# A change to a kernel

A Trainium2 kernel in Tile for eight cores. Each change is traced through the code before it is run; then its result is given, and at the end why.

## The inputs

From the reference program:

~~~python
D_MODEL = 1024
BATCH = 1
SEQ = 1024
DEPTH = 1
CHUNK = 64
N_META = 16
EPS = 1e-6
POOL_GROUPS = 4
POOL_WINDOWS = (2, 4, 8, 16)
POOL_WIDTH = D_MODEL // 4
POOL_GDIM = POOL_WIDTH // POOL_GROUPS
CONV_WIDTH = D_MODEL // 4
CONV_KSIZE = 31
FOX_HEADS = 8
FOX_HEAD_DIM = 64
FOX_WIDTH = FOX_HEADS * FOX_HEAD_DIM
Q_BLOCK = 128
N_BRANCH = 3
IN_SPLITS = (POOL_WIDTH, CONV_WIDTH, CONV_WIDTH, FOX_WIDTH, FOX_WIDTH, FOX_WIDTH, FOX_HEADS, N_BRANCH * D_MODEL)
N_IN = sum(IN_SPLITS)
N_GROUPS = 4
EXPERTS_PER_GROUP = 4
N_EXPERTS = N_GROUPS * EXPERTS_PER_GROUP
TOP_K = 2
EXPERT_HIDDEN = D_MODEL // 4
kernel_name = "hybrid_pool_conv_fox_hmoe_meta"
_drawn_inputs = setup_float32
def setup_float32(seed: int = 0) -> dict:
    key = jax.random.key(0)
    ks = jax.random.split(key, 32)
    f32 = jnp.float32
    nrm = lambda k, shape, s: (jax.random.normal(k, shape, f32) * s).astype(f32)
    D = D_MODEL
    return {
        "x": nrm(ks[0], (BATCH, SEQ, D), 1.0),
        "meta": nrm(ks[1], (N_META, D), 1.0),
        "norm1_g": 1.0 + nrm(ks[2], (DEPTH, D), 0.02),
        "w_in": nrm(ks[3], (DEPTH, D, N_IN), D ** -0.5),
        "b_forget": jax.random.uniform(ks[4], (DEPTH, FOX_HEADS), f32, 1.0, 6.0),
        "pool_w": nrm(ks[5], (DEPTH, POOL_GROUPS, POOL_GDIM, POOL_GDIM), POOL_GDIM ** -0.5),
        "pool_b": nrm(ks[6], (DEPTH, POOL_GROUPS, POOL_GDIM), 0.01),
        "pool_scale": 1.0 + nrm(ks[7], (DEPTH, POOL_WIDTH), 0.1),
        "conv_w": nrm(ks[8], (DEPTH, CONV_KSIZE, CONV_WIDTH), CONV_KSIZE ** -0.5),
        "conv_b": nrm(ks[9], (DEPTH, CONV_WIDTH), 0.01),
        "conv_ln_g": 1.0 + nrm(ks[10], (DEPTH, CONV_WIDTH), 0.02),
        "conv_ln_b": nrm(ks[11], (DEPTH, CONV_WIDTH), 0.01),
        "w_out_a": nrm(ks[12], (DEPTH, POOL_WIDTH, D), POOL_WIDTH ** -0.5),
        "w_out_b": nrm(ks[13], (DEPTH, CONV_WIDTH, D), CONV_WIDTH ** -0.5),
        "w_out_c": nrm(ks[14], (DEPTH, FOX_WIDTH, D), FOX_WIDTH ** -0.5),
        "w_o": nrm(ks[15], (DEPTH, D, D), D ** -0.5),
        "norm2_g": 1.0 + nrm(ks[16], (DEPTH, D), 0.02),
        "router_g": nrm(ks[17], (DEPTH, D, N_GROUPS), D ** -0.5),
        "router_g_b": nrm(ks[18], (DEPTH, N_GROUPS), 0.01),
        "router_e": nrm(ks[19], (DEPTH, D, N_EXPERTS), D ** -0.5),
        "router_e_b": nrm(ks[20], (DEPTH, N_EXPERTS), 0.01),
        "exp_w1": nrm(ks[21], (DEPTH, N_EXPERTS, D, EXPERT_HIDDEN), D ** -0.5),
        "exp_w3": nrm(ks[22], (DEPTH, N_EXPERTS, D, EXPERT_HIDDEN), D ** -0.5),
        "exp_w2": nrm(ks[23], (DEPTH, N_EXPERTS, EXPERT_HIDDEN, D), EXPERT_HIDDEN ** -0.5),
        "final_g": 1.0 + nrm(ks[24], (D,), 0.02),
    }
def setup_float32(seed=0):
    import zlib
    import numpy as np
    out = dict(_drawn_inputs(seed))
    spreads = {}
    factors = {'norm1_g': 2.754,
     'pool_b': 23.799,
     'conv_b': 5.543,
     'conv_ln_g': 16.46,
     'conv_ln_b': 32.451,
     'router_g_b': 20.557,
     'router_e_b': 43.311,
     'final_g': 8.083,
     'norm2_g': 6.217}
    for name, (base, spread) in spreads.items():
        noise = np.random.default_rng([zlib.crc32(name.encode()), seed]).standard_normal(out[name].shape)
        drawn = base * np.exp(spread * noise) if base else spread * noise
        out[name] = __import__('jax').numpy.asarray(drawn.astype(out[name].dtype))
    for name, factor in factors.items():
        out[name] = (out[name] * factor).astype(out[name].dtype)
    return out
def setup_inputs():
    return {k: jnp.asarray(v).astype(jnp.bfloat16) for k, v in setup_float32(0).items()}
~~~

## The kernel

This version passes the check below. Parts that the changes do not touch are left out, as marked.

~~~python
import numpy as np
import concourse.bass as bass
import concourse.tile as tile
from concourse import mybir
from concourse.libnrt import PhysicalAddress, get_dma_mask_from_physical, logical_to_physical_core_id
F32 = mybir.dt.float32
BF = mybir.dt.bfloat16
HF = mybir.dt.float16
ALU = mybir.AluOpType
ACT = mybir.ActivationFunctionType
AX = mybir.AxisListType
GROUPS = [list(range(8))]
EPS = 1e-6
CAP = 64
LIM = CAP
NEG = -1e30
def input_shard_spec():
    return {}
def kernel(tc, ins, outs):
    nc = tc.nc
    out = outs[0]
    from contextlib import ExitStack
    with ExitStack() as es:
        P = es.enter_context(tc.sbuf_pool(name="sb", bufs=1))
        PR = es.enter_context(tc.sbuf_pool(name="rot", bufs=2))
# ... lines 26 to 28 left out
        def T(shape, dt, name, tag=None):
            return P.tile(shape, dt, name=name, tag=tag or name)
        def A2(dt=F32):
            n = 1024 if dt == F32 else 2048
            return psA.tile([128, n], dt, name="pa", tag="pa")
        def B1(dt=F32):
            n = 512 if dt == F32 else 1024
            return psB.tile([128, n], dt, name="pb", tag="pb")
        def C1(dt=F32):
            n = 512 if dt == F32 else 1024
            return psC.tile([128, n], dt, name="pc", tag="pc")
        mm = nc.tensor.matmul
        V, S, G = nc.vector, nc.scalar, nc.gpsimd
# ... lines 42 to 44 left out
        id_f = T([128, 128], F32, "id_f")
        id_b = T([128, 128], BF, "id_b")
# ... lines 47 to 62 left out
        G.affine_select(out=id_f[:], in_=ones_f[:], pattern=[[-1, 128]], compare_op=ALU.is_equal, fill=0.0, base=0, channel_multiplier=1)
        V.tensor_copy(id_b[:], id_f[:])
        V.tensor_copy(id_h[:], id_f[:])
        SYNC = mybir.DependencyInfo(mybir.DependencyClass.Sync, mybir.DependencyReason.DATA)
        chain = []
        def load(dst, src, depth=2):
            d = nc.sync.dma_start(out=dst, in_=src)
            if len(chain) >= depth:
                tc.add_manual_dep(d.ins, chain[-depth].ins.name, SYNC, reason="paced loads")
            chain.append(d)
            return d
        x_all = T([128, 8, 1024], BF, "x_all", "w_o")
        x_own = T([128, 1024], BF, "x_own")
        x_hal = T([32, 1024], BF, "x_hal")
        x_meta = T([16, 1024], BF, "x_meta")
        hm_src = T([32, 1024], BF, "hm_src")
        hmask = T([32, 2], F32, "hmask")
# ... lines 80 to 92 left out
        S.dma_start(out=stage1[:], in_=ins["norm1_g"][0].rearrange("(c p) -> c p", p=128))
        S.dma_start(out=x_meta[:], in_=ins["meta"][:, :])
        for q in range(3):
            nc.sync.dma_start(out=w_own[:, :, q * 64:(q + 1) * 64], in_=wi[:, :, bass.ds(pid * 64 + 768 + q * 512, 64)])
        with nc.allow_non_contiguous_dma(reason="one forget column"):
# ... lines 98 to 124 left out
        load(w_oa, ins["w_out_a"][0].rearrange("(k p) n -> p k n", p=128))
        load(w_ob, ins["w_out_b"][0].rearrange("(k p) n -> p k n", p=128))
        load(w_oc[:], ins["w_out_c"][0].rearrange("(k p) n -> p k n", p=128))
        wov = ins["w_o"][0].rearrange("(k p) n -> p k n", p=128)
        load(w_o[:, 0:4], wov[:, 0:4])
        load(w_o[:, 4:8], wov[:, 4:8])
        load(g2bc[:], ins["norm2_g"][0].partition_broadcast(128))
        e13 = T([128, 2, 2, 8, 256], BF, "e13", "w_g0")
        e1, e3 = e13[:, 0], e13[:, 1]
        e2 = T([128, 2, 2, 1024], BF, "e2", "w_oab")
        for e in range(2):
            load(e1[:, e], ins["exp_w1"][0, bass.ds(pid + 8 * e, 1)].rearrange("a (k p) n -> p (a k) n", p=128))
            load(e3[:, e], ins["exp_w3"][0, bass.ds(pid + 8 * e, 1)].rearrange("a (k p) n -> p (a k) n", p=128))
        for e in range(2):
            load(e2[:, e], ins["exp_w2"][0, bass.ds(pid + 8 * e, 1)].rearrange("a (k p) n -> p (a k) n", p=128))
        fgbc = T([128, 1024], BF, "fgbc", "wos")
        load(fgbc[:], ins["final_g"][:].partition_broadcast(128))
        G.affine_select(out=tri[:], in_=ones_f[:], pattern=[[1, 128]], compare_op=ALU.is_ge, fill=0.0, base=0, channel_multiplier=-1)
        G.affine_select(out=cmask[:], in_=cmask[:], pattern=[[-1, 128]], compare_op=ALU.is_ge, fill=NEG, base=0, channel_multiplier=1)
        G.affine_select(out=cmaskT[:], in_=cmaskT[:], pattern=[[1, 128]], compare_op=ALU.is_ge, fill=NEG, base=0, channel_multiplier=-1)
        G.iota(iota[:], pattern=[[1, CAP]], base=128, channel_multiplier=0, allow_small_or_imprecise_dtypes=True)
        V.tensor_tensor(out=stri[:], in0=tri[:], in1=id_f[:], op=ALU.subtract)
        pwarm = A2()
        for i in range(6):
            mm(pwarm[:, 0:128], id_f[:], id_f[:], start=True, stop=True, skip_group_check=True)
        def warm(n):
            for _ in range(n):
                mm(pwarm[:, 512:1024], id_b[:], id_b[:].unsqueeze(1).to_broadcast([128, 4, 128]), start=True, stop=True, skip_group_check=True)
        def rsqrt(dst, src, n, scale, w=1):
            t = P.tile([128, w], F32, name="rs_t%d" % rsqrt.k)
            rsqrt.k += 1
            V.tensor_scalar(out=t[0:n], in0=src, scalar1=scale, scalar2=EPS, op0=ALU.mult, op1=ALU.add)
            G.tensor_tensor(out=dst, in0=t[0:n], in1=mhalf[0:n, 0:w], op=ALU.pow)
        rsqrt.k = 0
        vecT = T([128, 128], F32, "vecT")
        pv = B1(BF)
        nc.tensor.transpose(pv[:, 0:8], stage1[:], id_b[0:8, 0:8])
        g1T = T([128, 8], F32, "g1T")
        V.tensor_copy(g1T[:], pv[:, 0:8])
        def vec(nme, i):
            if nme == "norm1_g":
                return g1T[:, i:i + 1]
            k = rows[nme] + i
            return vecT[:, k:k + 1]
        wq = T([128, 8, 194], HF, "wq")
        wl = T([128, 8, 128], HF, "wl")
        wt32 = T([128, 8, 193], F32, "wt32", "t1")
        g1b = g1T[:].unsqueeze(2)
        xT = T([128, 8, 1040], BF, "xT")
        junk = T([128, 1024], BF, "junk")
        junk2 = T([128, 1024], BF, "junk2")
        ss = T([128, 12], F32, "ss")
        V.memset(ss[:, 8:9], 1.0)
        rstd_a = T([128, 9], F32, "rstd_a")
        qT = T([97, 1024], HF, "qT")
        kT = T([97, 1040], HF, "kT")
        V.memset(qT[64:96, :], 8.0)
        V.memset(kT[64:96, :], 0.0)
        V.memset(kT[96:97, :], 8.0)
        vt = T([128, 9, 66], HF, "vt")
        V.memset(vt[:, :, 64:66], 1.0)
        rep = T([128, 1040], F32, "rep")
# ... lines 187 to 192 left out
        def xpose(s):
            px = C1(BF) if s % 2 else B1(BF)
            pxv = px[:].rearrange("p (k t) -> p k t", k=8)
            for k in range(8):
                nc.tensor.transpose(pxv[:, k, :], x_all[:, s, k * 128:(k + 1) * 128], id_b[:])
            V.tensor_copy(xT[:, :, s * 128:(s + 1) * 128], pxv)
        def square(s, e):
            if e is S:
                S.activation(junk[:], x_all[:, s, :], ACT.Square, accum_out=ss[:, s:s + 1])
            else:
                e.scalar_tensor_tensor(out=junk2[:], in0=x_all[:, s, :], scalar=1.0, in1=x_all[:, s, :], op0=ALU.mult, op1=ALU.mult,
                                       accum_out=ss[:, s:s + 1])
        pqks = {}
        reps = {}
        def qk_mm(h, c0, c1, i_):
            n = c1 - c0
            if i_ == 0:
                pqks[h] = A2()
            for k in range(8):
                mm(pqks[h][:, 0:n], (wq, wl)[i_][:, k, 0:128], xT[:, k, c0:c1], start=(i_ == 0 and k == 0), stop=(i_ == 1 and k == 7))
        rstd_b = T([128, 9, 2], BF, "rstd_b")
        def rstd_pair(a, b):
            V.tensor_copy(rstd_b[:, a:b, 0], rstd_a[:, a:b])
            V.tensor_tensor(out=rstd_b[:, a:b, 1], in0=rstd_a[:, a:b], in1=rstd_b[:, a:b, 0], op=ALU.subtract)
        def rep_mm(h, c0, c1):
            prep_ = C1()
            for s in range(c0 // 128, (c1 + 127) // 128):
                n = min(128, c1 - s * 128)
                for i in range(2):
                    mm(prep_[:, s * 128 - c0:s * 128 - c0 + n], rstd_b[0:n, s, i:i + 1].to_broadcast([n, 128]), id_b[0:n, 0:n], start=(i == 0),
                       stop=(i == 1), skip_group_check=True)
            S.copy(rep[:, c0:c1], prep_[:, 0:c1 - c0])
        def qk_out(h, c0, c1):
            n = c1 - c0
            V.tensor_tensor(out=kT[0:64, c0:c1], in0=pqks[h][64:128, 0:n], in1=rep[64:128, c0:c1], op=ALU.mult)
            if h < 2:
                V.tensor_tensor(out=qT[0:64, c0:c1], in0=pqks[h][0:64, 0:n], in1=rep[0:64, c0:c1], op=ALU.mult)
        pvs = {}
        def vproj(t0, t1_):
            pvs[t0] = B1()
            for s in range(t0, t1_):
                n = 128 if s < 8 else 16
                for k in range(8):
                    mm(pvs[t0][0:n, (s - t0) * 66:(s - t0) * 66 + 66], xT[:, k, s * 128:s * 128 + n], wq[:, k, 128:194], start=(k == 0), stop=(k == 7),
                       skip_group_check=True)
        def vout(t0, t1_):
            pv3 = pvs[t0][:, 0:330].rearrange("p (a b) -> p a b", a=5)
            parts = [(128, t0, min(t1_, 8))] + ([(16, 8, 9)] if t1_ == 9 else [])
            for n, a_, b_ in parts:
                rb_ = rstd_a[0:n, a_:b_].unsqueeze(2)
                V.tensor_tensor(out=zt[0:n, a_:b_, :], in0=pv3[0:n, a_ - t0:b_ - t0, 64:66], in1=rb_.to_broadcast([n, b_ - a_, 2]), op=ALU.mult)
            c = slice(t0, t1_)
            V.scalar_tensor_tensor(out=z[:, c], in0=zt[:, c, 0], scalar=bfo[:], in1=zt[:, c, 1], op0=ALU.add, op1=ALU.add)
            V.tensor_scalar(out=zm[:, c], in0=z[:, c], scalar1=0.0, scalar2=None, op0=ALU.min)
            V.scalar_tensor_tensor(out=za[:, c], in0=zm[:, c], scalar=2.0, in1=z[:, c], op0=ALU.mult, op1=ALU.subtract)
            vout.last = G.tensor_tensor(out=za[:, c], in0=ebase[:, c], in1=za[:, c], op=ALU.pow)
            S.activation(za[:, c], za[:, c], ACT.Ln, bias=1.0)
        def vcopy(t0, t1_):
            pv3 = pvs[t0][:, 0:330].rearrange("p (a b) -> p a b", a=5)
            for n, a_, b_ in [(128, t0, min(t1_, 8))] + ([(16, 8, 9)] if t1_ == 9 else []):
                rb_ = rstd_a[0:n, a_:b_].unsqueeze(2)
                V.tensor_tensor(out=vt[0:n, a_:b_, 0:64], in0=pv3[0:n, a_ - t0:b_ - t0, 0:64], in1=rb_.to_broadcast([n, b_ - a_, 64]), op=ALU.mult)
        uh = T([128, 8, 160], HF, "uh")
        ul = T([128, 8, 160], HF, "ul")
        rstd = T([128, 1], F32, "rstd")
        rstd_h = T([32, 1], F32, "rstd_h")
        scn = T([128, 8], F32, "scn")
        F9 = T([128, 9], F32, "F9")
        F27 = T([128, 9, 2], HF, "F27")
        ET = mybir.EngineType
        tmp_h = T([128, 8, 160], F32, "tmp_h", "th")
        hal, hal2 = x_hal, hm_src
        xTo = T([128, 8, 128], BF, "xTo")
        rbs = T([128, 160], F32, "rbs", "dif")
        with tc.manual_schedule(engines={ET.PE, ET.Activation, ET.DVE, ET.Pool}):
            V.tensor_tensor(out=wt32[:], in0=w_own[:, :, 0:193], in1=g1b.to_broadcast([128, 8, 193]), op=ALU.mult)
            S.copy(wq[:, :, 0:193], wt32[:])
            warm(10)
            xpose(0)
            xpose(1)
            square(0, S)
            square(1, S)
            V.tensor_tensor(out=wq[:, :, 193:194], in0=wt32[:, :, 192:193], in1=wq[:, :, 192:193], op=ALU.subtract)
            G.tensor_tensor(out=wl[:], in0=wt32[:, :, 0:128], in1=wq[:, :, 0:128], op=ALU.subtract)
            warm(2)
            xpose(2)
            xpose(3)
            square(2, S)
            square(3, V)
            pxo = C1(BF)
            for k in range(8):
                nc.tensor.transpose(pxo[:, k * 128:(k + 1) * 128], x_own[:, k * 128:(k + 1) * 128], id_b[:])
            V.tensor_tensor(out=tmp_h[:, :, 32:160], in0=pxo[:].rearrange("p (k t) -> p k t", k=8), in1=g1b.to_broadcast([128, 8, 128]), op=ALU.mult)
            V.tensor_copy(xTo[:], pxo[:].rearrange("p (k t) -> p k t", k=8))
            qk_mm(0, 0, 512, 0)
            rsqrt(rstd_a[:, 0:4], ss[:, 0:4], 128, 1.0 / 1024, 4)
            xpose(4)
            xpose(5)
# ... lines 291 to 293 left out
            xpose(7)
            px2 = C1(BF)
            px2v = px2[:, 0:128].rearrange("p (k t) -> p k t", k=8)
            for k in range(8):
                nc.tensor.transpose(px2v[:, k, :], x_meta[:, k * 128:(k + 1) * 128], id_b[0:16, 0:16])
            V.tensor_copy(xT[:, :, 1024:1040], px2v)
            S.activation(junk[0:16], x_meta[:], ACT.Square, accum_out=ss[0:16, 8:9])
            square(7, S)
            rstd_pair(0, 4)
            vproj(0, 4)
            vproj(4, 9)
            vout(0, 4)
            square(6, V)
            rsqrt(rstd_a[:, 4:9], ss[:, 4:9], 128, 1.0 / 1024, 5)
            qk_mm(0, 0, 512, 1)
            rep_mm(0, 0, 512)
            vcopy(0, 4)
            rstd_pair(4, 9)
            rep_mm(1, 512, 1024)
            rep_mm(2, 1024, 1040)
            vout(4, 9)
            qk_out(0, 0, 512)
            vcopy(4, 9)
            qk_mm(1, 512, 1024, 0)
            V.tensor_tensor(out=lf[:], in0=zm[:], in1=za[:], op=ALU.subtract)
            V.tensor_tensor_scan(out=scn[:], data0=ones_f[:, 0:8], data1=lf[:, 0:8], initial=0.0, op0=ALU.mult, op1=ALU.add)
            V.tensor_scalar(out=hal2[:], in0=hm_src[:], scalar1=hmask[:, 1:2], scalar2=None, op0=ALU.mult)
            V.scalar_tensor_tensor(out=hal[:], in0=x_hal[:], scalar=hmask[:, 0:1], in1=hal2[:], op0=ALU.mult, op1=ALU.add)
            pF = B1()
            mm(pF[:, 0:9], tri[:], lf[:], start=True, stop=False, skip_group_check=True)
            mm(pF[:, 0:8], ones_f[0:16, :], lf[0:16, 8:9].to_broadcast([16, 8]), start=False, stop=False, skip_group_check=True)
            mm(pF[:, 1:8], ones_f[:], scn[:, 0:7], start=False, stop=True, skip_group_check=True)
            V.tensor_scalar(out=F9[:], in0=pF[:, 0:9], scalar1=-1.0, scalar2=60000.0, op0=ALU.mult, op1=ALU.min)
            V.tensor_copy(F27[:, :, 0], F9[:])
            V.tensor_tensor(out=F27[:, :, 1], in0=F9[:], in1=F27[:, :, 0], op=ALU.subtract)
            S.activation(lnw[:], za[:, 8:9], ACT.Exp)
            S.activation(junk[0:32], hal[:], ACT.Square, accum_out=ss[0:32, 10:11])
            S.activation(junk[:], x_own[:], ACT.Square, accum_out=ss[:, 9:10])
            qk_mm(1, 512, 1024, 1)
            qk_mm(2, 1024, 1040, 0)
            qk_mm(2, 1024, 1040, 1)
            pN = B1(HF)
            for s in range(8):
                nc.tensor.transpose(pN[0:2, s * 128:s * 128 + 128], F27[:, s, :], id_h[:])
            pN2 = B1(HF)
            nc.tensor.transpose(pN2[0:2, 0:16], F27[0:16, 8, :], id_h[0:16, 0:16])
            V.tensor_tensor(out=kT[0:64, 1024:1040], in0=pqks[2][64:128, 0:16], in1=rep[64:128, 1024:1040], op=ALU.mult)
            V.tensor_tensor(out=kT[0:64, 512:1024], in0=pqks[1][64:128, 0:512], in1=rep[64:128, 512:1024], op=ALU.mult)
            S.copy(kT[64:66, 0:512], pN[0:2, 0:512])
            S.copy(kT[64:66, 512:1024], pN[0:2, 512:1024])
            V.tensor_copy(kT[64:66, 1024:1040], pN2[0:2, 0:16])
            V.tensor_tensor(out=qT[0:64, 512:1024], in0=pqks[1][0:64, 0:512], in1=rep[0:64, 512:1024], op=ALU.mult)
            rsqrt(rstd_h[:], ss[0:32, 10:11], 32, 1.0 / 1024)
            rsqrt(rstd[:], ss[:, 9:10], 128, 1.0 / 1024)
            pxh = C1(BF)
            for k in range(8):
                nc.tensor.transpose(pxh[:, k * 32:(k + 1) * 32], hal[:, k * 128:(k + 1) * 128], id_b[0:32, 0:32])
        late = []
        for g in range(4):
            c, h = g // 2, g % 2
            late.append(lambda c=c, h=h, g=g: G.dma_start(out=pw[h * 64:h * 64 + 64, c, h * 64:h * 64 + 64], in_=ins["pool_w"][0, g]))
        late.append(lambda: G.dma_start(out=rb_g[:, 0:4], in_=ins["router_g_b"][0].partition_broadcast(128)))
        late.append(lambda: G.dma_start(out=rb_g[:, 4:20], in_=ins["router_e_b"][0].partition_broadcast(128)))
        oS = T([128, 8, 104], HF, "oS")
        gw32 = T([128, 8, 20], F32, "gw32")
        gwr = T([128, 8, 40], HF, "gwr")
        wosT = T([128, 8, 128], BF, "wosT", "junk2")
        lw = T([128, 80], F32, "lw")
        worf = T([128, 20], F32, "worf")
# ... lines 363 to 366 left out
        nm16 = T([128, 8], HF, "nm16")
        oR = T([128, 8, 104], HF, "oR")
        den = T([128, 8, 1], F32, "den")
        ab = T([128, 2, 160], F32, "ab")
        th = T([128, 2, 160], F32, "th2")
        glu = T([128, 2, 160], F32, "glu")
        pab = {}
        def ab_mm(ch, i_):
            if i_ == 0:
                pab[ch] = B1() if ch == 4 else C1()
            for k in range(8):
                mm(pab[ch][:, 0:160], w_ab[:, k, ch * 128:(ch + 1) * 128], (uh, ul)[i_][:, k, :], start=(i_ == 0 and k == 0), stop=(i_ == 1 and k == 7))
        def abproj(ch):
            ab_mm(ch, 0)
            ab_mm(ch, 1)
            return pab[ch]
        def meta_scores(half):
            i0 = half * 4
            pSm = B1()
            for i in range(i0, i0 + 4):
                mm(pSm[:, (i - i0) * 16:(i - i0) * 16 + 16], qT[0:96, i * 128:(i + 1) * 128], kT[0:96, 1024:1040], start=True, stop=True,
                   skip_group_check=True)
            V.reduce_max(mxm[:, i0:i0 + 4], pSm[:, 0:64].rearrange("p (a b) -> p a b", a=4), axis=AX.X)
        def scores(i, pS, o):
            W = 128 * (i + 1)
            for a in range(0, W, 512):
                b = min(W, a + 512)
                mm(pS[:, o + a:o + b], qT[0:96, i * 128:(i + 1) * 128], kT[0:96, a:b], start=True, stop=(b < W), skip_group_check=True)
                if b == W:
                    mm(pS[:, o + W - 128:o + W], id_b[:], cmask[:], start=False, stop=True, skip_group_check=True)
        def rowmax(i, pS, o):
            V.reduce_max(mxs[:, i:i + 1], pS[:, o:o + 128 * (i + 1)], axis=AX.X)
        def negmax(half):
            i0 = half * 4
            V.tensor_tensor(out=mxs[:, i0:i0 + 4], in0=mxs[:, i0:i0 + 4], in1=mxm[:, i0:i0 + 4], op=ALU.max)
            V.tensor_scalar(out=nm16[:, i0:i0 + 4], in0=mxs[:, i0:i0 + 4], scalar1=-0.125, scalar2=None, op0=ALU.mult)
        def maxrow(half):
            i0 = half * 4
            pM = B1(HF)
            for i in range(4):
                nc.tensor.transpose(pM[0:1, i * 128:(i + 1) * 128], nm16[:, i0 + i:i0 + i + 1], id_h[:])
            S.copy(qT[96:97, i0 * 128:i0 * 128 + 512], pM[0:1, 0:512])
        pos = {}
        def probs(half, js, pST, pe_, eo):
            i0 = half * 4
            off = 0
            n = 16 if js[0] == 8 else 128
            for j in js:
                qa = max(i0, j) if j < 8 else i0
                Q = (i0 + 4 - qa) * 128
                mm(pST[0:n, off:off + Q], kT[:, j * 128:j * 128 + n], qT[:, qa * 128:(i0 + 4) * 128], start=True, stop=(j < i0 or j == 8),
                   skip_group_check=True)
                if i0 <= j < 8:
                    mm(pST[:, off:off + 128], id_b[:], cmaskT[:], start=False, stop=True, skip_group_check=True)
                pos[half, j] = (n, qa, pe_, eo + off)
                off += Q
            S.activation(pe_[0:n, eo:eo + off], pST[0:n, 0:off], ACT.Exp, scale=0.125)
        pof = {}
        def weigh(half):
            i0 = half * 4
            po = pof[half] = B1()
            for i in range(i0, i0 + 4):
                lst = [8] + list(range(i + 1))
                for m_, j in enumerate(lst):
                    n, qa, pe_, off = pos[half, j]
                    c_ = off + (i - qa) * 128
                    mm(po[:, (i - i0) * 65:(i - i0) * 65 + 65], pe_[0:n, c_:c_ + 128], vt[0:n, j, 0:65],
                       start=(m_ == 0), stop=(m_ == len(lst) - 1), skip_group_check=True)
        def outs_(half):
            i0 = half * 4
            pov = pof[half][:, 0:260].rearrange("p (a b) -> p a b", a=4)
            V.reciprocal(den[:, i0:i0 + 4, :], pov[:, :, 64:65])
            V.tensor_tensor(out=oS[:, i0:i0 + 4, 0:64], in0=pov[:, :, 0:64], in1=den[:, i0:i0 + 4, :].to_broadcast([128, 4, 64]), op=ALU.mult)
        def pet(j0, half):
            return T([128, 1024], HF, "pe%d_%d" % (j0, half), "pe%d" % j0)
        with tc.manual_schedule(engines={ET.PE, ET.Activation, ET.DVE}):
            meta_scores(0)
            pA, pB = A2(), A2()
            scores(0, pA, 0)
            scores(1, pA, 128)
            scores(2, pA, 512)
            scores(3, pB, 0)
            pr_bc = C1()
            mm(pr_bc[:, 0:32], rstd_h[:].to_broadcast([32, 128]), id_f[0:32, 0:32], start=True, stop=True, skip_group_check=True)
            mm(pr_bc[:, 32:160], rstd[:].to_broadcast([128, 128]), id_f[:], start=True, stop=True, skip_group_check=True)
            S.copy(rbs[:], pr_bc[:, 0:160])
            V.tensor_tensor(out=tmp_h[:, :, 0:32], in0=pxh[:, 0:256].rearrange("p (k t) -> p k t", k=8), in1=g1b.to_broadcast([128, 8, 32]), op=ALU.mult)
            pow_last = G.tensor_tensor(out=tmp_h[:], in0=tmp_h[:], in1=rbs[:].unsqueeze(1).to_broadcast([128, 8, 160]), op=ALU.mult)
            rows = {}
            r = 0
            for nme, cnt in (("norm2_g", 8), ("pool_b", 2), ("pool_scale", 2),
                             ("conv_b", 2), ("conv_ln_g", 2), ("conv_ln_b", 2), ("conv_w", 62)):
                rows[nme] = r
                if nme == "pool_b":
                    src = ins[nme][0].rearrange("a b -> (a b)").rearrange("(c p) -> c p", p=128)
                elif nme == "conv_w":
                    src = ins[nme][0].rearrange("k (c p) -> (k c) p", p=128)
                else:
                    src = ins[nme][0].rearrange("(c p) -> c p", p=128)
                d = G.dma_start(out=stage[r:r + cnt, :], in_=src)
                tc.add_manual_dep(d.ins, pow_last.ins.name, SYNC, reason="late small loads")
                r += cnt
            rowmax(0, pA, 0)
            rowmax(1, pA, 128)
            rowmax(2, pA, 512)
            rowmax(3, pB, 0)
            negmax(0)
            pwo = C1(BF)
            for k in range(8):
                nc.tensor.transpose(pwo[:, k * 128:(k + 1) * 128], wos[:, k * 128:(k + 1) * 128], id_b[:])
            S.copy(wosT[:], pwo[:].rearrange("p (k t) -> p k t", k=8))
            p4 = A2()
            scores(4, p4, 0)
            rowmax(4, p4, 0)
            maxrow(0)
            p5 = A2()
            scores(5, p5, 0)
            rowmax(5, p5, 0)
            e0 = pet(0, 0)
            probs(0, (0,), C1(), e0, 0)
            probs(0, (1, 3), C1(), e0, 512)
            p6 = A2()
            scores(6, p6, 0)
            rowmax(6, p6, 0)
            probs(0, (2,), B1(), pet(2, 0), 0)
            probs(0, (8,), C1(), pet(8, 0), 0)
            S.copy(uh[:], tmp_h[:])
            ul_op = G.tensor_tensor(out=ul[:], in0=tmp_h[:], in1=uh[:], op=ALU.subtract)
            meta_scores(1)
            p7 = A2()
            scores(7, p7, 0)
            rowmax(7, p7, 0)
            negmax(1)
            weigh(0)
            ab_mm(5, 0)
            maxrow(1)
            outs_(0)
            ab_mm(3, 0)
            probs(1, (0, 1), A2(), pet(0, 1), 0)
            probs(1, (2, 3), A2(), pet(2, 1), 0)
            ab_mm(4, 0)
            probs(1, (4, 5), A2(), pet(4, 1), 0)
            ab_mm(5, 1)
            S.activation(th[:, 1, :], pab[5][:, 0:160], ACT.Tanh, scale=0.5)
            probs(1, (6, 7), A2(), pet(6, 1), 0)
            ab_mm(3, 1)
            V.scalar_tensor_tensor(out=glu[:, 1, :], in0=th[:, 1, :], scalar=1.0, in1=pab[3][:, 0:160], op0=ALU.add, op1=ALU.mult)
            ab_mm(4, 1)
            S.activation(th[:, 0, :], pab[4][:, 0:160], ACT.Tanh, scale=0.5)
            probs(1, (8,), B1(), pet(8, 1), 0)
            pv2_ = C1(BF)
            nc.tensor.transpose(pv2_[:, 0:128], stage[:], id_b[:])
            V.tensor_copy(vecT[:], pv2_[:, 0:128])
            V.tensor_tensor(out=gw32[:], in0=w_r[:], in1=vecT[:, 0:8].unsqueeze(2).to_broadcast([128, 8, 20]), op=ALU.mult)
            V.tensor_copy(gwr[:, :, 0:20], gw32[:])
            V.tensor_tensor(out=gwr[:, :, 20:40], in0=gw32[:], in1=gwr[:, :, 0:20], op=ALU.subtract)
            abproj(2)
            V.scalar_tensor_tensor(out=glu[:, 0, :], in0=th[:, 0, :], scalar=1.0, in1=pab[2][:, 0:160], op0=ALU.add, op1=ALU.mult)
            weigh(1)
            plw = C1()
            for k in range(8):
                mm(plw[:, 0:40], wosT[:, k, :], gwr[:, k, :], start=(k == 0), stop=(k == 7), skip_group_check=True)
            for k in range(8):
                mm(plw[:, 40:80], xTo[:, k, :], gwr[:, k, :], start=(k == 0), stop=(k == 7), skip_group_check=True)
            V.tensor_copy(lw[:], plw[:, 0:80])
            V.tensor_tensor(out=worf[:], in0=lw[:, 0:20], in1=lw[:, 20:40], op=ALU.add)
            V.tensor_copy(worp[:, 0:20], worf[:])
            V.tensor_tensor(out=worp[:, 20:40], in0=worf[:], in1=worp[:, 0:20], op=ALU.subtract)
            outs_(1)
        V.tensor_tensor(out=lgx[:], in0=lw[:, 40:60], in1=lw[:, 60:80], op=ALU.add)
        for f_ in late:
            tc.add_manual_dep(f_().ins, ul_op.ins.name, SYNC, reason="late small loads")
        G.tensor_copy(oS[:, :, 64:104], worp[:].unsqueeze(1).to_broadcast([128, 8, 40]))
        def exchange(dst, src, pat, kind, n=1):
            with tc.collective(replica_groups=GROUPS, shared_outs=[dst], sems=1) as cc:
                (recv,) = cc.sems
                inc = cc.remote_dma_broadcast_einops(dst, src, remote_sem=recv, **{kind: pat})
                cc.wait_inc(recv, inc, acquire=[dst])
        exchange(oR[:], oS[:], "R p S f -> S p R f", "rearrange")
        with tc.manual_schedule(engines={ET.PE}):
            for c in range(2):
                pa_ = abproj(c)
                S.copy(ab[:, c, :], pa_[:, 0:160])
            cacc = T([128, 2, 128], F32, "cacc")
            cac2 = T([128, 2, 128], F32, "cac2")
            hv = T([128, 6], F32, "hv")
            for n_, (nme, f_) in enumerate((("conv_b", 2.0), ("conv_ln_g", 0.25), ("conv_ln_b", 0.5))):
                V.tensor_scalar(out=hv[:, 2 * n_:2 * n_ + 2], in0=vecT[:, rows[nme]:rows[nme] + 2], scalar1=f_, scalar2=None, op0=ALU.mult)
            NP = 25
            prod = T([128, NP, 128], F32, "prod", "xT")
            for k in range(NP):
                S.activation(prod[:, k, :], glu[:, 1, 33 - NP + k:161 - NP + k], ACT.Copy, scale=vec("conv_w", (31 - NP + k) * 2 + 1))
                if k % 5 == 4 and k > 5:
                    G.tensor_tensor(out=prod[:, 0:5, :], in0=prod[:, 0:5, :], in1=prod[:, k - 4:k + 1, :], op=ALU.add)
# ... lines 561 to 563 left out
            for c, n_k in ((1, 31 - NP), (0, 31)):
                V.tensor_scalar(out=cacc[:, c, :], in0=glu[:, c, 2:130], scalar1=vec("conv_w", c), scalar2=hv[:, c:c + 1], op0=ALU.mult, op1=ALU.add)
                V.tensor_scalar(out=cac2[:, c, :], in0=glu[:, c, 3:131], scalar1=vec("conv_w", 2 + c), scalar2=None, op0=ALU.mult)
                for k in range(2, n_k):
                    acc = (cac2 if k % 2 else cacc)[:, c, :]
                    V.scalar_tensor_tensor(out=acc, in0=glu[:, c, 2 + k:130 + k], scalar=vec("conv_w", k * 2 + c), in1=acc, op0=ALU.mult, op1=ALU.add)
                V.tensor_tensor(out=cacc[:, c, :], in0=cacc[:, c, :], in1=cac2[:, c, :], op=ALU.add)
            V.tensor_tensor(out=cacc[:, 1, :], in0=cacc[:, 1, :], in1=prod[:, 0, :], op=ALU.add)
            def split(name, src, shape, fast=False):
                h = T(shape, HF, name + "_h")
                l = T(shape, HF, name + "_l")
                if fast:
                    S.copy(h[:], src)
                    V.tensor_tensor(out=l[:], in0=src, in1=h[:], op=ALU.subtract)
                else:
                    G.tensor_copy(h[:], src)
                    G.tensor_tensor(out=l[:], in0=src, in1=h[:], op=ALU.subtract)
                return h, l
            s2 = T([128, 2, 160], F32, "s2")
            s4 = T([128, 2, 160], F32, "s4")
            s8 = T([128, 160], F32, "s8")
            s16 = T([128, 160], F32, "s16")
            G.tensor_tensor(out=s2[:, :, 1:160], in0=ab[:, 0:2, 1:160], in1=ab[:, 0:2, 0:159], op=ALU.add)
            G.tensor_tensor(out=s4[:, :, 3:160], in0=s2[:, :, 3:160], in1=s2[:, :, 1:158], op=ALU.add)
            G.tensor_tensor(out=s8[:, 7:160], in0=s4[:, 1, 7:160], in1=s4[:, 1, 3:156], op=ALU.add)
            G.tensor_tensor(out=s16[:, 15:160], in0=s8[:, 15:160], in1=s8[:, 7:152], op=ALU.add)
            dif = T([128, 2, 128], F32, "dif")
            for pr0, c, st, wd in ((0, 0, s2[0:64, 0, 32:160], 2), (64, 0, s4[64:128, 0, 32:160], 4),
                                   (0, 1, s8[0:64, 32:160], 8), (64, 1, s16[64:128, 32:160], 16)):
                V.scalar_tensor_tensor(out=dif[pr0:pr0 + 64, c, :], in0=st, scalar=1.0 / wd, in1=ab[pr0:pr0 + 64, c, 32:160],
                                       op0=ALU.mult, op1=ALU.subtract)
            dh, dl = split("dif", dif[:], [128, 2, 128])
            gt = T([128, 3, 8, 128], F32, "gt", "w_ab")
            def gates(b, hf):
                pg = C1()
                for ct in range(4):
                    ch = hf * 4 + ct
                    for k in range(8):
                        mm(pg[:, ct * 128:(ct + 1) * 128], w_g[b][:, k, ch * 128:(ch + 1) * 128], uh[:, k, 32:160], start=(k == 0), stop=(k == 7),
                           skip_group_check=True)
                S.activation(gt[:, b, hf * 4:hf * 4 + 4, :].rearrange("p a b -> p (a b)"), pg[:], ACT.Tanh, scale=0.5)
# ... lines 605 to 662 left out
        R = T([128, 128], F32, "rt")
# ... lines 664 to 680 left out
        ohf = oneh[:].rearrange("p e s -> p (e s)")
        def keep_warm(src, n):
            pz = A2()
            for _ in range(n):
                mm(pz[:, 0:512], id_b[:], src, start=True, stop=True, skip_group_check=True)
        def mean_eps(acc, n):
            V.tensor_scalar(out=acc[:, n:n + 1], in0=acc[:, 0:1], scalar1=1.0 / 1024, scalar2=EPS, op0=ALU.mult, op1=ALU.add)
            for i in range(1, n):
                yield
                V.scalar_tensor_tensor(out=acc[:, n:n + 1], in0=acc[:, i:i + 1], scalar=1.0 / 1024, in1=acc[:, n:n + 1], op0=ALU.mult, op1=ALU.add)
            yield
        with tc.manual_schedule(engines={ET.PE, ET.Activation, ET.DVE, ET.Pool}):
# ... lines 693 to 762 left out
            def one_hot(h):
                es_ = slice(h * 8, h * 8 + 8)
                V.tensor_tensor(out=oneh[:, es_, :], in0=iota[:].unsqueeze(1).to_broadcast([128, 8, CAP]),
                                in1=posm[:, es_].unsqueeze(2).to_broadcast([128, 8, CAP]), op=ALU.is_equal)
# ... lines 767 to 795 left out
            keep_warm(disp[:, 2, :, 0:64], 2)
        def exchange(dst, src, pat):
            n = len(dst)
            with tc.collective(replica_groups=GROUPS, shared_outs=dst, sems=n) as cc:
                incs = [cc.remote_dma_broadcast_einops(dst[i], src[i], remote_sem=cc.sems[i], rearrange=pat) for i in range(n)]
                for i in range(n):
                    cc.wait_inc(cc.sems[i], incs[i], acquire=[dst[i]])
        exchange([mrv[:, i] for i in range(4)], [disp[:, i] for i in range(4)], "R p S f -> S p R f")
        n_max = nc.values_load(cnt[0:1, 16:17], min_val=0, max_val=128)
        with tc.If(n_max > LIM):
# ... lines 806 to 817 left out
            with tc.For_i(0, 16) as e:
                n_e = nc.values_load(cnt[0:1, bass.ds(e, 1)], min_val=0, max_val=128)
                with tc.If(n_e > LIM):
# ... lines 821 to 824 left out
                    for m in range(2):
# ... lines 826 to 829 left out
                        sl_ = PR.tile([128, 512], F32, name="silu_o", tag="silu")
# ... lines 831 to 839 left out
        for e in range(2):
            for m in range(2):
# ... lines 842 to 845 left out
                sl_ = PR.tile([128, 512], F32, name="silu", tag="silu")
# ... lines 847 to 884 left out
        G.tensor_tensor(out=rstd3[:], in0=ss3[:, 4:5], in1=mhalf[0:128, 0:1], op=ALU.pow)
        of = T([128, 1024], BF, "of", "x_hal")
        S.activation(of[:, 0:384], h3g[:, 0:384], ACT.Copy, scale=rstd3[:])
        V.tensor_scalar(out=of[:, 384:1024], in0=h3g[:, 384:1024], scalar1=rstd3[:], scalar2=None, op0=ALU.mult)
# ... lines 889 to 906 left out
~~~

## The check

Each version is built for the chip and then run in the instruction-level simulator with its race detector on. The run must end, and the outputs must be finite and agree with the reference within bounds. A version can fail by a data race, a semaphore race, a deadlock, NaN or inf, wrong values, a read of memory that it has not written, or a refusal by the build. The simulator fills memory that was never written with NaN and refuses most reads of bytes that still belong to an earlier tile. Tile gives a tile its slot at its first write; tiles of one tag take their slots in the order in which the code first writes them, while other ready work may be reordered; a deadlock over slots is found when the kernel is built.

## Change 1, to the kernel above

~~~diff
--- before.py
+++ after.py
@@ -174,7 +174,7 @@
         junk = T([128, 1024], BF, "junk")
         junk2 = T([128, 1024], BF, "junk2")
         ss = T([128, 12], F32, "ss")
-        V.memset(ss[:, 8:9], 1.0)
+        V.memset(ss[:, 8:11], 1.0)
         rstd_a = T([128, 9], F32, "rstd_a")
         qT = T([97, 1024], HF, "qT")
         kT = T([97, 1040], HF, "kT")
@@ -254,16 +254,16 @@
                 V.tensor_tensor(out=vt[0:n, a_:b_, 0:64], in0=pv3[0:n, a_ - t0:b_ - t0, 0:64], in1=rb_.to_broadcast([n, b_ - a_, 64]), op=ALU.mult)
         uh = T([128, 8, 160], HF, "uh")
         ul = T([128, 8, 160], HF, "ul")
-        rstd = T([128, 1], F32, "rstd")
-        rstd_h = T([32, 1], F32, "rstd_h")
+        rstd2c = T([128, 2], F32, "rstd2c")
+        rstd, rstd_h = rstd2c[:, 0:1], rstd2c[0:32, 1:2]
+        ssh = T([32, 2], F32, "ssh")
+        dmask = T([32, 2, 32], BF, "dmask")
         scn = T([128, 8], F32, "scn")
         F9 = T([128, 9], F32, "F9")
         F27 = T([128, 9, 2], HF, "F27")
         ET = mybir.EngineType
         tmp_h = T([128, 8, 160], F32, "tmp_h", "th")
-        hal, hal2 = x_hal, hm_src
         xTo = T([128, 8, 128], BF, "xTo")
-        rbs = T([128, 160], F32, "rbs", "dif")
         with tc.manual_schedule(engines={ET.PE, ET.Activation, ET.DVE, ET.Pool}):
             V.tensor_tensor(out=wt32[:], in0=w_own[:, :, 0:193], in1=g1b.to_broadcast([128, 8, 193]), op=ALU.mult)
             S.copy(wq[:, :, 0:193], wt32[:])
@@ -302,12 +302,20 @@
             rstd_pair(0, 4)
             vproj(0, 4)
             vproj(4, 9)
+            for i in range(2):
+                V.tensor_scalar(out=dmask[:, i, :], in0=id_b[0:32, 0:32], scalar1=hmask[:, i:i + 1], scalar2=None, op0=ALU.mult)
+            S.activation(junk[:], x_own[:], ACT.Square, accum_out=ss[:, 9:10])
+            S.activation(junk[0:32], x_hal[:], ACT.Square, accum_out=ssh[:, 0:1])
             vout(0, 4)
+            S.activation(junk[0:32], hm_src[:], ACT.Square, accum_out=ssh[:, 1:2])
             square(6, V)
             rsqrt(rstd_a[:, 4:9], ss[:, 4:9], 128, 1.0 / 1024, 5)
             qk_mm(0, 0, 512, 1)
             rep_mm(0, 0, 512)
             vcopy(0, 4)
+            V.tensor_tensor(out=ssh[:], in0=ssh[:], in1=hmask[:], op=ALU.mult)
+            V.tensor_tensor(out=ss[0:32, 10:11], in0=ssh[:, 0:1], in1=ssh[:, 1:2], op=ALU.add)
+            rsqrt(rstd2c[:], ss[:, 9:11], 128, 1.0 / 1024, 2)
             rstd_pair(4, 9)
             rep_mm(1, 512, 1024)
             rep_mm(2, 1024, 1040)
@@ -317,8 +325,15 @@
             qk_mm(1, 512, 1024, 0)
             V.tensor_tensor(out=lf[:], in0=zm[:], in1=za[:], op=ALU.subtract)
             V.tensor_tensor_scan(out=scn[:], data0=ones_f[:, 0:8], data1=lf[:, 0:8], initial=0.0, op0=ALU.mult, op1=ALU.add)
-            V.tensor_scalar(out=hal2[:], in0=hm_src[:], scalar1=hmask[:, 1:2], scalar2=None, op0=ALU.mult)
-            V.scalar_tensor_tensor(out=hal[:], in0=x_hal[:], scalar=hmask[:, 0:1], in1=hal2[:], op0=ALU.mult, op1=ALU.add)
+            pxh = C1()
+            for k in range(8):
+                for i, src in enumerate((x_hal, hm_src)):
+                    mm(pxh[:, k * 32:(k + 1) * 32], src[:, k * 128:(k + 1) * 128], dmask[:, i, :], start=(i == 0), stop=(i == 1), skip_group_check=True)
+            pr_bc = C1()
+            mm(pr_bc[:, 0:32], rstd_h.to_broadcast([32, 128]), id_f[0:32, 0:32], start=True, stop=True, skip_group_check=True)
+            mm(pr_bc[:, 32:160], rstd.to_broadcast([128, 128]), id_f[:], start=True, stop=True, skip_group_check=True)
+            V.tensor_tensor(out=tmp_h[:, :, 0:32], in0=pxh[:, 0:256].rearrange("p (k t) -> p k t", k=8), in1=g1b.to_broadcast([128, 8, 32]), op=ALU.mult)
+            V.tensor_tensor(out=tmp_h[:], in0=tmp_h[:], in1=pr_bc[:, 0:160].unsqueeze(1).to_broadcast([128, 8, 160]), op=ALU.mult)
             pF = B1()
             mm(pF[:, 0:9], tri[:], lf[:], start=True, stop=False, skip_group_check=True)
             mm(pF[:, 0:8], ones_f[0:16, :], lf[0:16, 8:9].to_broadcast([16, 8]), start=False, stop=False, skip_group_check=True)
@@ -327,8 +342,8 @@
             V.tensor_copy(F27[:, :, 0], F9[:])
             V.tensor_tensor(out=F27[:, :, 1], in0=F9[:], in1=F27[:, :, 0], op=ALU.subtract)
             S.activation(lnw[:], za[:, 8:9], ACT.Exp)
-            S.activation(junk[0:32], hal[:], ACT.Square, accum_out=ss[0:32, 10:11])
-            S.activation(junk[:], x_own[:], ACT.Square, accum_out=ss[:, 9:10])
+            S.copy(uh[:], tmp_h[:])
+            ul_op = G.tensor_tensor(out=ul[:], in0=tmp_h[:], in1=uh[:], op=ALU.subtract)
             qk_mm(1, 512, 1024, 1)
             qk_mm(2, 1024, 1040, 0)
             qk_mm(2, 1024, 1040, 1)
@@ -343,11 +358,6 @@
             S.copy(kT[64:66, 512:1024], pN[0:2, 512:1024])
             V.tensor_copy(kT[64:66, 1024:1040], pN2[0:2, 0:16])
             V.tensor_tensor(out=qT[0:64, 512:1024], in0=pqks[1][0:64, 0:512], in1=rep[0:64, 512:1024], op=ALU.mult)
-            rsqrt(rstd_h[:], ss[0:32, 10:11], 32, 1.0 / 1024)
-            rsqrt(rstd[:], ss[:, 9:10], 128, 1.0 / 1024)
-            pxh = C1(BF)
-            for k in range(8):
-                nc.tensor.transpose(pxh[:, k * 32:(k + 1) * 32], hal[:, k * 128:(k + 1) * 128], id_b[0:32, 0:32])
         late = []
         for g in range(4):
             c, h = g // 2, g % 2
@@ -373,7 +383,7 @@
         pab = {}
         def ab_mm(ch, i_):
             if i_ == 0:
-                pab[ch] = B1() if ch == 4 else C1()
+                pab[ch] = C1()
             for k in range(8):
                 mm(pab[ch][:, 0:160], w_ab[:, k, ch * 128:(ch + 1) * 128], (uh, ul)[i_][:, k, :], start=(i_ == 0 and k == 0), stop=(i_ == 1 and k == 7))
         def abproj(ch):
@@ -446,12 +456,6 @@
             scores(1, pA, 128)
             scores(2, pA, 512)
             scores(3, pB, 0)
-            pr_bc = C1()
-            mm(pr_bc[:, 0:32], rstd_h[:].to_broadcast([32, 128]), id_f[0:32, 0:32], start=True, stop=True, skip_group_check=True)
-            mm(pr_bc[:, 32:160], rstd[:].to_broadcast([128, 128]), id_f[:], start=True, stop=True, skip_group_check=True)
-            S.copy(rbs[:], pr_bc[:, 0:160])
-            V.tensor_tensor(out=tmp_h[:, :, 0:32], in0=pxh[:, 0:256].rearrange("p (k t) -> p k t", k=8), in1=g1b.to_broadcast([128, 8, 32]), op=ALU.mult)
-            pow_last = G.tensor_tensor(out=tmp_h[:], in0=tmp_h[:], in1=rbs[:].unsqueeze(1).to_broadcast([128, 8, 160]), op=ALU.mult)
             rows = {}
             r = 0
             for nme, cnt in (("norm2_g", 8), ("pool_b", 2), ("pool_scale", 2),
@@ -464,7 +468,7 @@
                 else:
                     src = ins[nme][0].rearrange("(c p) -> c p", p=128)
                 d = G.dma_start(out=stage[r:r + cnt, :], in_=src)
-                tc.add_manual_dep(d.ins, pow_last.ins.name, SYNC, reason="late small loads")
+                tc.add_manual_dep(d.ins, ul_op.ins.name, SYNC, reason="late small loads")
                 r += cnt
             rowmax(0, pA, 0)
             rowmax(1, pA, 128)
@@ -474,11 +478,13 @@
             pwo = C1(BF)
             for k in range(8):
                 nc.tensor.transpose(pwo[:, k * 128:(k + 1) * 128], wos[:, k * 128:(k + 1) * 128], id_b[:])
-            S.copy(wosT[:], pwo[:].rearrange("p (k t) -> p k t", k=8))
             p4 = A2()
             scores(4, p4, 0)
             rowmax(4, p4, 0)
             maxrow(0)
+            abproj(5)
+            S.copy(wosT[:], pwo[:].rearrange("p (k t) -> p k t", k=8))
+            S.activation(th[:, 1, :], pab[5][:, 0:160], ACT.Tanh, scale=0.5)
             p5 = A2()
             scores(5, p5, 0)
             rowmax(5, p5, 0)
@@ -489,39 +495,36 @@
             scores(6, p6, 0)
             rowmax(6, p6, 0)
             probs(0, (2,), B1(), pet(2, 0), 0)
+            abproj(3)
+            V.scalar_tensor_tensor(out=glu[:, 1, :], in0=th[:, 1, :], scalar=1.0, in1=pab[3][:, 0:160], op0=ALU.add, op1=ALU.mult)
             probs(0, (8,), C1(), pet(8, 0), 0)
-            S.copy(uh[:], tmp_h[:])
-            ul_op = G.tensor_tensor(out=ul[:], in0=tmp_h[:], in1=uh[:], op=ALU.subtract)
             meta_scores(1)
             p7 = A2()
             scores(7, p7, 0)
             rowmax(7, p7, 0)
             negmax(1)
             weigh(0)
-            ab_mm(5, 0)
+            abproj(4)
+            S.activation(th[:, 0, :], pab[4][:, 0:160], ACT.Tanh, scale=0.5)
             maxrow(1)
             outs_(0)
-            ab_mm(3, 0)
+            abproj(2)
+            V.scalar_tensor_tensor(out=glu[:, 0, :], in0=th[:, 0, :], scalar=1.0, in1=pab[2][:, 0:160], op0=ALU.add, op1=ALU.mult)
             probs(1, (0, 1), A2(), pet(0, 1), 0)
             probs(1, (2, 3), A2(), pet(2, 1), 0)
-            ab_mm(4, 0)
-            probs(1, (4, 5), A2(), pet(4, 1), 0)
-            ab_mm(5, 1)
-            S.activation(th[:, 1, :], pab[5][:, 0:160], ACT.Tanh, scale=0.5)
-            probs(1, (6, 7), A2(), pet(6, 1), 0)
-            ab_mm(3, 1)
-            V.scalar_tensor_tensor(out=glu[:, 1, :], in0=th[:, 1, :], scalar=1.0, in1=pab[3][:, 0:160], op0=ALU.add, op1=ALU.mult)
-            ab_mm(4, 1)
-            S.activation(th[:, 0, :], pab[4][:, 0:160], ACT.Tanh, scale=0.5)
-            probs(1, (8,), B1(), pet(8, 1), 0)
             pv2_ = C1(BF)
             nc.tensor.transpose(pv2_[:, 0:128], stage[:], id_b[:])
             V.tensor_copy(vecT[:], pv2_[:, 0:128])
             V.tensor_tensor(out=gw32[:], in0=w_r[:], in1=vecT[:, 0:8].unsqueeze(2).to_broadcast([128, 8, 20]), op=ALU.mult)
             V.tensor_copy(gwr[:, :, 0:20], gw32[:])
             V.tensor_tensor(out=gwr[:, :, 20:40], in0=gw32[:], in1=gwr[:, :, 0:20], op=ALU.subtract)
-            abproj(2)
-            V.scalar_tensor_tensor(out=glu[:, 0, :], in0=th[:, 0, :], scalar=1.0, in1=pab[2][:, 0:160], op0=ALU.add, op1=ALU.mult)
+            abproj(0)
+            S.copy(ab[:, 0, :], pab[0][:, 0:160])
+            probs(1, (4, 5), A2(), pet(4, 1), 0)
+            abproj(1)
+            probs(1, (6, 7), A2(), pet(6, 1), 0)
+            S.copy(ab[:, 1, :], pab[1][:, 0:160])
+            probs(1, (8,), B1(), pet(8, 1), 0)
             weigh(1)
             plw = C1()
             for k in range(8):
@@ -544,9 +547,6 @@
                 cc.wait_inc(recv, inc, acquire=[dst])
         exchange(oR[:], oS[:], "R p S f -> S p R f", "rearrange")
         with tc.manual_schedule(engines={ET.PE}):
-            for c in range(2):
-                pa_ = abproj(c)
-                S.copy(ab[:, c, :], pa_[:, 0:160])
             cacc = T([128, 2, 128], F32, "cacc")
             cac2 = T([128, 2, 128], F32, "cac2")
             hv = T([128, 6], F32, "hv")
~~~

### Trace

1. Hunks in order.
 - memset widened to `ss[:, 8:11]`.
 - `rstd2c` [128,2] F32 with views `rstd`, `rstd_h`; new `ssh` [32,2] and `dmask` [32,2,32] BF; `hal`, `hal2` and `rbs` (tag "dif") go.
 - After `vproj(4, 9)`: DVE writes `dmask`, ACT squares `x_own`, `x_hal`, `hm_src`.
 - After `vcopy(0, 4)`: DVE combines `ssh`, one two-column `rsqrt`.
 - Blended halo replaced by PE matmuls into `pxh` (tag pc, now F32); `pr_bc` (pc) and both `tmp_h` products move here, the second from Pool to DVE.
 - `uh` and `ul` move into block 1; old rsqrts and transposes go.
 - `pab[4]` moves from pb to pc.
 - Stage DMAs depend on `ul_op`.
 - `wosT` copy and the abproj calls reordered; `ab` copies move from block 3 to block 2.

2. Does `ss[:, 9:11]` hold written values on all 128 partitions? Column 9 comes from `accum_out=ss[:, 9:10]` over 128 rows. Column 10 rows 0-31 come from the DVE add; rows 32-127 hold 1.0 from the memset. The accumulator output replaces rather than adds: `ss[:, 0:1]` was never preset in the kernel, and the square is right there. No NaN enters the pow; rows 32-127 of `rstd2c[:, 1]` are finite and unread, since `rstd_h` is `rstd2c[0:32, 1:2]`.

3. `ssh`: both columns are written by ACT on 32 rows before `V.tensor_tensor(out=ssh[:], in0=ssh[:], in1=hmask[:]...)`. That DVE instruction is later in code, and Tile makes the cross-engine wait. `hmask` is [32,2] F32, the same shape. `mhalf[0:n, 0:w]` with w=2: an earlier call takes w=5, so the width is there.

4. Is the halo value the same? Old: `x_hal*h0 + hm_src*h1`, rounded to BF, then transposed. New: out[m,t] = sum over p of src[p,m]*id[p,t]*hmask[p,i], i.e. src[t,m]*h_i[t], summed over i=0,1. lhsT is [32,128], rhs [32,32], out [128,32]; the contraction matches. The sum of squares uses h0*Sx + h1*Sm, equal to the old one if each row's mask pair is 0/1 and not both 1. The lines that fill `hmask` are left out. The name and the two-source blend fit a selector; a row with both 0 gives 0 squares, a finite EPS rsqrt and a product of 0, as before.

5. `pxh` accumulation: k=0 i=0 start, i=1 stop; k=1 start, and so on to k=7 at columns 224:256. Each start clears the has_written bits of the whole bank but not the data, as the Trainium skill's PSUM page states. Would a clear spoil an open group? Each pair finishes before the next k starts, and matmuls run in program order on PE, so no group is open at a clear. 256 F32 columns are 1 KiB of a 2 KiB bank.

6. Operands: `rstd_h.to_broadcast([32, 128])` is called on a slice, like `rstd_b[0:n, s, i:i + 1].to_broadcast`. The two `tmp_h` products each have one PSUM input (`pxh`, then `pr_bc`) and one SBUF input, which meets the one-PSUM-tensor limit for DVE. Moving the second product off Pool is needed for reading `pr_bc`, and it is on V. `ul_op` on Pool reads `tmp_h` and `uh`, both SBUF. All start at partition 0.

7. First block's slots, with pc at 2: the old code held `pab[5]` and `pab[3]` in pc together, so at least 2 exist. pc order: ..., `px2`, rep 0, rep 1, rep 2, `pxh`, `pr_bc`. `pxh` needs rep 1, freed by `S.copy(rep...)`; `pr_bc` needs rep 2, likewise earlier in code. Both are read by the DVE products directly after. Could DVE and PE wait in a circle? DVE's product waits for PE's `pr_bc`, PE waits for Pool's pow, Pool for DVE's earlier tensor_scalar and ACT's earlier square. All edges point back in code.

8. Pool order in block 1: vout pow, rstd_a pow, rstd2c pow, vout pow, `ul_op`. `ul_op` waits for `S.copy(uh[:], tmp_h[:])`, placed just before; ACT reaches it after `lnw`. `qk_mm(1, 512, 1024, 1)` does not depend on it.

9. Second block, pc: `pwo`, pab5, probs(0), probs(1,3), pab3, probs 8, pab4, pab2, `pv2_`, pab0, pab1, `plw`. With the `wosT` copy delayed, does a third tile arrive before `pwo` is read? After pab5 come `S.copy(wosT[:]...)` and the Tanh, and only then does probs(0) need `pwo`'s slot. probs(1,3) needs pab5: Tanh issued before it. pab3 needs probs(0): its Exp precedes. pab4 needs pab3: the `glu` DVE read precedes. `pv2_` needs pab4: Tanh precedes. pab0 needs pab2: `glu[:, 0, :]` read precedes. pab1 needs `pv2_`, read by the vecT copy. `plw` needs pab0, copied before. The late `S.copy(ab[:, 1, :]...)` blocks nothing, because no pc tile lies between.

10. pb without pab4: scores-meta 0, pM, probs(2), meta 1, po 0, pM 1, probs 8, po 1. `pM` 1 takes meta 1's slot, reduced already; probs 8 takes po 0's, read by `outs_(0)`; po 1 takes pM 1's. pa keeps its order; probs(4,5) and (6,7) follow freed tiles.

11. Reads of moved names: `th[:, 1, :]` is written before `glu[:, 1, :]`, `th[:, 0, :]` before `glu[:, 0, :]`. `ab` is allocated before block 2, written at both c, then read by Pool's `s2`. `wosT` shares "junk2"; its last junk2 writer is `square(6, V)` in block 1, and `plw` reads `wosT` much later. abproj needs `w_ab` sooner, but its slot successor `gt` is still written after. The load line for `w_ab` is left out; the old `ab_mm(5, 0)` also stood ahead of `gates`, so a load that waited on gates could not have served it either.

12. Removed waits: `pow_last` ordered the stage DMAs; `ul_op` replaces it, also on Pool and later than `tmp_h`'s last write. `late` still finds `ul_op`. `x_hal` is no longer written in place, and "of" in its slot waits for the PE and ACT readers by Tile's release. `rbs` leaves "dif".

13. Space: rows gain about 128 B for `dmask` and small `ssh`; two tiny tiles merge and a temporary goes. The total cannot be formed; growth is small.

14. No fault is found. The riskiest access is the read of `ss[:, 9:11]` over 128 rows, closed by `V.memset(ss[:, 8:11], 1.0)`. Next is the delayed `pwo` read, closed by the `wosT` copy preceding `probs(0, (0,), C1(), e0, 0)`. The version should pass.

Verdict before the run: it passes the check (chance of passing: 87 in 100).

### Result

The version passed the check.

## Why change 1 passed

A near version read memory that it had not written, or went out of bounds:

~~~text
concourse.bass_interp.WorkerFailure: Worker process crashed during simulation: 1 (exit code 1), 2 (exit code 1), 3 (exit code 1), 4 (exit code 1), 5 (exit code 1), 6 (exit code 1), 7 (exit code 1), 8 (exit code 1)
Worker 1 raised RuntimeError: Attempt to read data for sbuf tensor ss_226 (id: 51) accessed memory that's partially uninitialized
(The other workers' errors are in this exception's `raised`, and on stderr.)
~~~

From that version to this one:

~~~diff
--- before.py
+++ after.py
@@ -175,5 +175,5 @@
         junk2 = T([128, 1024], BF, "junk2")
         ss = T([128, 12], F32, "ss")
-        V.memset(ss[:, 8:9], 1.0)
+        V.memset(ss[:, 8:11], 1.0)
         rstd_a = T([128, 9], F32, "rstd_a")
         qT = T([97, 1024], HF, "qT")
~~~

The easiest place to break is the merged call `rsqrt(rstd2c[:], ss[:, 9:11], 128, 1.0 / 1024, 2)`. Its `V.tensor_scalar` reads two columns on 128 partitions. Column 9 is filled on all rows by `accum_out=ss[:, 9:10]`. Column 10 gets only rows 0 to 31, from `V.tensor_tensor(out=ss[0:32, 10:11], ...)`. Rows 32 to 127 have no other printed writer, so `V.memset(ss[:, 8:11], 1.0)` must supply them.

The near version differs only there, with `ss[:, 8:9]`. Its run stopped with "sbuf tensor ss_226 (id: 51) accessed memory that's partially uninitialized". The message names the tensor but not the instruction; the merged call is the only printed read of columns 9 and 10, the two that the narrower memset leaves out. The deciding rule, that a DVE instruction's read of bytes never written is refused, comes from the check and the message. In the old code column 10 was read only through `ss[0:32, 10:11]`, so it needed no filler.

The filler cannot reach a result: `rstd_h` is `rstd2c[0:32, 1:2]`, and the matmul reads only those rows.

The new `pxh` groups also hold. Each start/stop pair closes before the next start, and the Trainium skill's PSUM page says that a start clears bits, not data. Each DVE product has one PSUM input.

On a chip. No chip run of this version is shown, and a pass in the simulator leaves that open.

The trace in hindsight. Step 2 decided it, and step 14 named the same line as closing the riskiest read; the near run confirms that the widened memset is needed.

Step 8's "Pool order in block 1: vout pow, rstd_a pow, rstd2c pow" is incomplete: the `wl` subtract and the pow for `rstd_a[:, 0:4]` come first. The conclusion stands.

Step 10 used two pb slots without counting. The lines that make the pools are left out, and the printed code does not prove a second pb slot: `vproj(4, 9)` stands before `vout(0, 4)`, but on another engine, so with one slot it could wait for the first tile's readers. With at least two each of pa (two banks a tile) and pc, the eight banks leave at most two for pb.

Step 2's "never preset" and step 4's 0/1 mask rested on left-out lines; the pass supports the resulting values, without showing those lines.

To carry over. When two row-wise computations of different partition heights are merged into one full-height call, check that every row and column the wide read covers has been written, and that the filler rows are not used afterwards.
